# A change to a kernel

A Trainium2 kernel in raw Bass. Each change is traced through the code before it is run; then its result is given, and at the end why.

## The inputs

From the reference program:

~~~python
D_MODEL = 1024
BATCH = 1
SEQ = 1024
DEPTH = 2
DEC_BATCH = 8
DEC_SEQ = 8
PAST_LEN = 2048
PAGE_SIZE = 128
F32 = jnp.float32
N_EVEN = (DEPTH + 1) // 2
N_ODD = DEPTH // 2
GLA_HEADS = 4
GLA_DK = 64
GLA_DV = 128
GLA_GATE_RANK = 16
GLA_TAU = 16.0
GLA_CHUNK = 16
DSA_HEADS = 8
DSA_KV_HEADS = 2
DSA_GROUP = DSA_HEADS // DSA_KV_HEADS
HEAD_DIM = 64
IDX_HEADS = 8
IDX_DIM = 64
DSA_TOPK = 256
DSA_QBLOCK = 128
SWA_HEADS = 16
SWA_KV_HEADS = 4
SWA_GROUP = SWA_HEADS // SWA_KV_HEADS
WINDOW = 128
ROPE_THETA = 150000.0
D_FF = -(-8 * D_MODEL // (3 * 256)) * 256
ALPHA = (2.0 * DEPTH) ** 0.25
BETA = (8.0 * DEPTH) ** -0.25
LN_EPS = 1e-5
RMS_EPS = 1e-6
EVEN_COLS = (GLA_HEADS * GLA_DK, GLA_HEADS * GLA_DK, GLA_HEADS * GLA_DV, GLA_HEADS * GLA_DV, GLA_GATE_RANK,
             DSA_HEADS * HEAD_DIM, DSA_KV_HEADS * HEAD_DIM, DSA_KV_HEADS * HEAD_DIM,
             IDX_HEADS * IDX_DIM, IDX_DIM, IDX_HEADS)
EVEN_MIX = GLA_HEADS * GLA_DV + DSA_HEADS * HEAD_DIM
def setup_inputs(seed: int = 0) -> dict:
    key = jax.random.key(seed)
    ks = iter(jax.random.split(key, 32))
    nrm = lambda shape, scale: jax.random.normal(next(ks), shape, F32) * scale
    n_pages = PAST_LEN // PAGE_SIZE
    n_used = DEC_BATCH * n_pages
    n_pool = n_used + (n_used + 3) // 4
    perm = jax.random.permutation(next(ks), n_pool)
    page_table = perm[:n_used].reshape(DEC_BATCH, n_pages).astype(jnp.int32)
    return {
        "x_prompt": nrm((BATCH, SEQ, D_MODEL), 1.0),
        "x_sample": nrm((DEC_BATCH, DEC_SEQ, D_MODEL), 1.0),
        "cache_k": nrm((N_EVEN, n_pool, PAGE_SIZE, DSA_KV_HEADS, HEAD_DIM), 1.0),
        "cache_v": nrm((N_EVEN, n_pool, PAGE_SIZE, DSA_KV_HEADS, HEAD_DIM), 1.0),
        "cache_idx": nrm((N_EVEN, n_pool, PAGE_SIZE, IDX_DIM), 1.0),
        "state_gla": nrm((N_EVEN, DEC_BATCH, GLA_HEADS, GLA_DK, GLA_DV), 1.0),
        "state_swa_k": nrm((N_ODD, DEC_BATCH, WINDOW, SWA_KV_HEADS, HEAD_DIM), 1.0),
        "state_swa_v": nrm((N_ODD, DEC_BATCH, WINDOW, SWA_KV_HEADS, HEAD_DIM), 1.0),
        "page_table": page_table,
        "w_in_even": nrm((N_EVEN, D_MODEL, sum(EVEN_COLS)), D_MODEL ** -0.5),
        "gla_gate_w2": nrm((N_EVEN, GLA_GATE_RANK, GLA_HEADS * GLA_DK), GLA_GATE_RANK ** -0.5),
        "gla_gate_b": nrm((N_EVEN, GLA_HEADS * GLA_DK), 0.1),
        "gla_norm_g": 1.0 + nrm((N_EVEN, GLA_DV), 0.02),
        "w_out_even": nrm((N_EVEN, EVEN_MIX, D_MODEL), EVEN_MIX ** -0.5 * BETA),
        "w_in_odd": nrm((N_ODD, D_MODEL, sum(ODD_COLS)), D_MODEL ** -0.5),
        "swa_sinks": nrm((N_ODD, SWA_HEADS), 1.0),
        "w_out_odd": nrm((N_ODD, ODD_MIX, D_MODEL), ODD_MIX ** -0.5 * BETA),
        "ffn_w_gu": nrm((DEPTH, D_MODEL, 2 * D_FF), D_MODEL ** -0.5),
        "ffn_w_down": nrm((DEPTH, D_FF, D_MODEL), D_FF ** -0.5 * BETA),
        "ln_g": 1.0 + nrm((DEPTH, 2, D_MODEL), 0.02),
        "ln_b": nrm((DEPTH, 2, D_MODEL), 0.02),
    }
def setup_inputs(seed=0):
    import zlib
    import numpy as np
    out = dict(_drawn_inputs(seed))
    spreads = {}
    factors = {'gla_norm_g': 31.054,
     'swa_sinks': 8.0,
     'cache_k': 4.07,
     'cache_v': 3.288,
     'cache_idx': 3.466}
    for name, (base, spread) in spreads.items():
        noise = np.random.default_rng([zlib.crc32(name.encode()), seed]).standard_normal(out[name].shape)
        drawn = base * np.exp(spread * noise) if base else spread * noise
        out[name] = __import__('jax').numpy.asarray(drawn.astype(out[name].dtype))
    for name, factor in factors.items():
        out[name] = (out[name] * factor).astype(out[name].dtype)
    return out
~~~

## The kernel

This version passes the check below. Parts that the changes do not touch are left out, as marked.

~~~python
from contextlib import ExitStack
import math
import concourse.bass as bass
from concourse import mybir
ALU = mybir.AluOpType
ACT = mybir.ActivationFunctionType
AX_X = mybir.AxisListType.X
F32 = mybir.dt.float32
F32R = mybir.dt.float32r
BF16 = mybir.dt.bfloat16
I32 = mybir.dt.int32
U8 = mybir.dt.uint8
P = 128
D = 1024
KD = D // P
SEQ, DEC_BATCH, DEC_SEQ = 1024, 8, 8
NS = DEC_BATCH * DEC_SEQ
NT = SEQ // P
NTOK = SEQ + NS
TILES = NT + 1
ALPHA = 4.0 ** 0.25
LN_EPS, RMS_EPS = 1e-5, 1e-6
GLA_H, DK, DV, TAU = 4, 64, 128, 16.0
# ... lines 24 to 26 left out
C_GQ, C_GK, C_GV, C_GR, C_GG, C_IK, C_IW, C_DK, C_DV, C_DQ, C_IQ, C_END = (
# ... lines 28 to 47 left out
        at = [eng.value_load(pages[0:1, bass.ds(g * group + (b * PAGES + r), 1)], min_val=0, max_val=n_pool - 1) for r in range(group)]
# ... lines 49 to 71 left out
    def link(ins):
        count[0] += 1
        ins.then_inc(sem, 1)
        eng.wait_ge(sem, count[0])
# ... lines 76 to 79 left out
        ins = nc.vector.tensor_scalar(junk[g], x, cand[:, g:g + 1].bitcast(F32), None, ALU.is_ge, ALU.add, accum_out=cnt[:, g:g + 1])
    link(ins)
    link(nc.vector.tensor_scalar(flip[:, :], cnt[:, :], float(TOPK), -1.0 if b == SIGN_BIT else float(1 << b), ALU.is_lt, ALU.mult))
    link(nc.vector.scalar_tensor_tensor(out=cand[:, :], in0=flip[:, :], scalar=(1 << b) >> 1, in1=cand[:, :],
                                        op0=ALU.bitwise_xor, op1=ALU.bitwise_xor))
# ... lines 85 to 87 left out
    link(nc.vector.tensor_scalar(below, x, thr, None, ALU.is_lt, ALU.add, accum_out=num))
    link(nc.vector.tensor_tensor_scan(count, ones.to_broadcast([P, n]), equal, 0.0, ALU.mult, ALU.add))
    link(nc.vector.scalar_tensor_tensor(out=num, in0=num, scalar=float(TOPK - n), in1=count[:, n - 1:n], op0=ALU.add, op1=ALU.add))
    link(nc.vector.scalar_tensor_tensor(out=equal, in0=count, scalar=num, in1=equal, op0=ALU.is_gt, op1=ALU.mult))
def even_in(nc, st, A, C, O, x_tile, H, Hs):
    dq = halved([by_group(W_DQ)])
    PROJ = [(C_IQ, [(0, W_IQ, NP)]), (C_IQ + NP, [(0, W_IQ + NP, NP)]),
            (C_GG, [(0, W_GG, 16), (C_IK - C_GG, W_IK, 64), (C_IK + 64 - C_GG, W_IK, 72)]),
            (C_GQ, [(0, W_GQ, NP)]), (C_GK, [(0, W_GK, NP)]), (C_GV, [(0, W_GV, NP)]), (C_GV + NP, [(0, W_GV + NP, NP)]),
            (C_GR, [(0, W_GR, NP)]), (C_GR + NP, [(0, W_GR + NP, NP)]),
            (C_DQ, dq[0]), (C_DQ + NP, dq[1]), (C_DK, [(0, W_DK, NP)])]
    NCH, NB, CW, ND, NL = len(PROJ), (TILES + 1) // 2, 9, NT // 2, 8
# ... lines 100 to 108 left out
    for i in range(NT):
        for l in range(NL):
# ... lines 111 to 117 left out
    NB2, NQ = DEC_BATCH // 2, 4
# ... lines 119 to 122 left out
    with ExitStack() as ctx:
# ... lines 124 to 129 left out
        w2, ng = sb("w2", [17, 256]), sb("ng", [P, DV])
        lev, bsel = sb("lev", [P, NL, P], U8), sb("bsel", [NS, 8])
        ps = ctx.enter_context(nc.psum_tensor("ine_ps", [P, 8, 512], F32))
# ... lines 133 to 233 left out
        with ExitStack() as early, nc.Block() as block:
# ... lines 235 to 237 left out
            pages = isb("pages", [1, DEC_BATCH * PAGES], I32)
# ... lines 239 to 252 left out
            ix_in = [isem(f"pages{b}") for b in range(DEC_BATCH)]
# ... lines 254 to 269 left out
            def _(sp):
# ... lines 271 to 277 left out
                for dst, src in ((w2[0:16, :], A["gla_gate_w2"][0]), (w2[16:17, :], A["gla_gate_b"]), (ng[:, :], bcast_rows(A["gla_norm_g"], DV)),
# ... lines 279 to 326 left out
            def _(pe):
                I64 = st.ident[0:NS, 0:NS]
                for i in range(TILES):
                    r = rows(i)
                    pe.wait_ge(x_in[i % 2], 16 * (i // 2 + 1))
                    for h in range(2):
# ... lines 333 to 335 left out
                        for k in range(4):
                            kk = 4 * h + k
                            last = nc.tensor.transpose(ps[:, j % 8, k * P:k * P + r],
                                                       xbuf[0:r, i % 2, kk * P:(kk + 1) * P], st.ident[0:r, 0:r])
# ... lines 340 to 351 left out
                def page_transposes(m):
# ... lines 353 to 360 left out
                    for j in range(4):
                        last = nc.tensor.transpose(work[:, j * P:(j + 1) * P],
                                                   index_slot(p)[:, 4 * c + j, :, :].rearrange("p f d -> p (f d)"), st.ident[:, :])
# ... lines 364 to 493 left out
        gsb = lambda n, s, d=F32: ctx.enter_context(nc.sbuf_tensor(f"gla_{n}", s, d))
        gsem = lambda n: st.sem(f"gla_{n}")
        S = gsb("S", [P, 2, DV])
        SS = stage[:, :, :, :].rearrange("p a b c -> p (a b c)").rearrange("p (b r v) -> p b r v", b=DEC_BATCH, r=2)
        qT, kT = gsb("qT", [P, 2, 2, P]), gsb("kT", [P, 2, 2, P])
        ggT = gsb("ggT", [17, P])
        z, az = gsb("z", [P, 256]), gsb("az", [P, 256])
        z_hi, z_lo = gsb("z_hi", [P, 256], F32R), gsb("z_lo", [P, 256], F32R)
        sums_p, sums_s = gsb("sums", [P, NL + 1, P], F32R), gsb("sums8", [NS, 2, NS], F32R)
        EE = gsb("E", [P, 2, NL + 1, 2, P])
        KQ = gsb("KQ", [P, NL - 1, 2, P])
        flat = KQ[:, :, :, :].rearrange("p l a t -> p (l a t)")
        raw_p = flat[:, 0:(NL + 1) * P].rearrange("p (l t) -> p l t", t=P)
# ... lines 507 to 513 stand in the diff
        t_done, t_act, gg_act = gsem("qk_transposed"), gsem("qk_copied"), gsem("gg_copied")
        gg_done, gg_one, z_done, zm_done = gsem("gg_transposed"), gsem("gate_row_of_ones"), gsem("z_done"), gsem("z_clipped")
        sums_in, sums_ready, lg_done, kq_done, late_done = gsem("sum_matrices_in"), gsem("sum_matrices"), gsem("log_gates"), gsem("keys_queries_mixed"), gsem("late_scaled")
        az_done, ln_done = gsem("az_done"), gsem("ln_done")
# ... lines 518 to 530 stand in the diff
        for i in range(TILES):
            lev0.append(lev0[-1] + lv(i))
        half = lambda h: slice(64 * (h % 2), 64 * (h % 2) + 64)
        def parts(i):
            return ((0, 2), (2, 4), (4, 6), (6, 8), (8, 9)) if i < NT else ((0, 1), (1, 4), (4, 5))
        part0 = [0]
        for i in range(TILES):
# ... lines 538 to 541 left out
        def gate_levels(i, a, b):
            l0, l1 = (NL, NL + 1) if i == NT and a == 4 else (a, b)
            return EE[:, i % 2, l0:l1, :, 0:rows(i)]
        def final_decay(i, p, b):
            t = (rows(i) if i < NT else 8 * b + 8) - 1
            return EE[:, i % 2, NL, p, t:t + 1]
        with nc.Block() as block:
            @block.sync
            def _(sp):
# ... lines 551 to 572 left out
                for hf in range(2):
                    sp.dma_start(SS[64 * hf:64 * hf + 64, :, :, :],
# ... lines 575 to 582 left out
                sp.wait_ge(kv_used, NT + DEC_BATCH)
                for hf in range(2):
                    sp.dma_start(O[11][0].rearrange("b (r f) d v -> f d b r v", f=2)[hf],
                                 SS[64 * hf:64 * hf + 64, :, :, :]).then_inc(s_out, 16)
# ... lines 587 to 590 left out
            def _(pe):
# ... lines 592 to 595 left out
                def gate_inputs(i):
                    r = rows(i)
                    nc.tensor.transpose(misc[0:16, 256:256 + r], tile_of(i)[0:r, C_GG:C_GG + 16], st.ident[0:r, 0:r]).then_inc(gg_done, 1)
# ... lines 599 to 620 left out
                def qk_transposes(i):
                    r, T = rows(i), tile_of(i)
                    pe.wait_ge(az_done, i + 1)
                    pe.wait_ge(zm_done, i + 1)
                    for p in range(2):
                        nc.tensor.transpose(misc[:, p * P:p * P + r], T[0:r, C_GQ + p * P:C_GQ + (p + 1) * P], st.ident[0:r, 0:r])
                        last = nc.tensor.transpose(misc[:, (2 + p) * P:(2 + p) * P + r], T[0:r, C_GK + p * P:C_GK + (p + 1) * P],
                                                   st.ident[0:r, 0:r])
                    last.then_inc(t_done, 1)
                def level(i, l):
                    r, s, g = rows(i), i % 2, lev0[i] + l
                    if g >= 1:
                        pe.wait_ge(lev_used, g)
                    if l == 0:
                        pe.wait_ge(t_act, i + 1)
                        if i >= 1:
                            pe.wait_ge(o_act, i)
                    if l == 1:
                        pe.wait_ge(qk_done, i + 1)
                    if l == 4:
                        pe.wait_ge(late_done, i + 1)
                    for h in range(GLA_H):
                        kk = kT[half(h), s, h // 2, 0:r] if l == 0 else EE[half(h), s, l, h // 2, 0:r]
                        qq = qT[half(h), s, h // 2, 0:r] if l == 0 else EE[half(h), s, l, h // 2, 0:r]
                        last = nc.tensor.matmul(pair[0:r, h % 2, (h // 2) * P:(h // 2) * P + r], kk, qq, start=True, stop=True)
                    last.then_inc(lev_done, 1)
                def kin_transposes(i):
# ... lines 648 to 651 left out
                    for p in range(2):
                        last = nc.tensor.transpose(misc[0:r, p * P:(p + 1) * P], kin[:, p, 0:r], st.ident[:, :])
                    last.then_inc(kt_done, 1)
                def outputs(i):
                    r, T = rows(i), tile_of(i)
                    pe.wait_ge(lev_used, lev0[i + 1])
                    pe.wait_ge(late_done, i + 1)
# ... lines 659 to 673 stand in the diff
                        last = nc.tensor.matmul(bank[half(h), (h // 2) * DV:(h // 2 + 1) * DV], kin_of(h // 2)[:, half(h)],
                                                T[0:rows(i), C_GV + h * DV:C_GV + (h + 1) * DV], start=True, stop=True)
                    last.then_inc(kv_done, 1)
                gate_inputs(0)
                project(HEAD_UNITS[0])
                gates(0)
# ... lines 680 to 684 left out
                for i in range(NT):
                    for l in range(NL):
# ... lines 687 to 698 left out
                        level(i, l)
# ... lines 700 to 702 left out
                    pe.wait_ge(kt_act, i + 1)
                    pe.wait_ge(e_done, part0[i + 2])
                    state_products(i, misc, lambda p: kinT[:, p, :])
                level(NT, 0)
                kin_transposes(NT)
                level(NT, 1)
                pe.wait_ge(late_done, NT + 1)
# ... lines 710 to 730 stand in the diff
                projection = splitting_and_evictions(act, CW, NCH, RING, late_evac)
                def gate_inputs(i):
                    act.wait_ge(gg_done, i + 1)
                    if i >= 1:
                        act.wait_ge(z_done, i)
                    if i == 0:
# ... lines 737 to 747 left out
                def qk_copies(i):
                    r = rows(i)
                    act.wait_ge(t_done, i + 1)
                    if i >= 2:
                        act.wait_ge(lev_used, lev0[i - 1])
                        act.wait_ge(late_done, i - 1)
                        act.wait_ge(kq_done, i - 1)
                    mv = misc.rearrange("p (a t) -> p a t", a=4)
                    nc.scalar.mul(qT[:, i % 2, :, 0:r], mv[:, 0:2, 0:r], DK ** -0.5)
# ... lines 757 to 761 left out
                            act.wait_ge(lev_used, lev0[i - 1])
                        act.wait_ge(x_done, part0[i] + n + 1)
                        nc.scalar.activation(gate_levels(i, a, b), exponents_of(i, a, b), ACT.Exp, scale=1 / TAU).then_inc(e_done, 1)
                def output_copies(i):
                    r = rows(i)
                    act.wait_ge(o_done, i + 1)
# ... lines 768 to 774 stand in the diff
                def output_squares(i):
                    r = rows(i)
                    act.wait_ge(o_act, i + 1)
                    for h in range(GLA_H):
                        ins = nc.scalar.activation(junk[0:r, :], o_sb[0:r, h % 2, h // 2, :], ACT.Square, accum_out=ssq[0:r, h:h + 1])
                        if h < GLA_H - 1:
                            link(ins)
# ... lines 782 to 798 left out
                for i in range(NT):
                    for l in range(NL):
# ... lines 801 to 818 left out
                            nc.scalar.preload_act_table(ACT.Exp)
                            if i >= 1:
                                inverse_rms(i - 1)
                        if l in PARTS_AT:
                            decays(i + 1, *PARTS_AT[l])
                output_copies(NT - 1)
                output_squares(NT - 1)
# ... lines 826 to 834 stand in the diff
                inverse_rms(NT)
            @block.gpsimd
            def _(pool):
                projection = low_parts(pool, nc.gpsimd.tensor_tensor, CW, NCH, RING)
                def gate(i):
                    r = rows(i)
                    pool.wait_ge(silu_done, i + 1)
                    g4 = tile_of(i)[0:r, C_GR:C_GR + 512].rearrange("p (h v) -> p h v", h=4)
                    nc.gpsimd.tensor_tensor(g4, g4, ng[0:r, :].unsqueeze(1).to_broadcast([r, 4, DV]), ALU.mult).then_inc(gate_done, 1)
                def mix(i):
                    r = rows(i)
                    pool.wait_ge(t_act, i + 1)
                    if i >= 1:
                        pool.wait_ge(late_done, i)
                    else:
                        pool.wait_ge(sums_ready, 2)
                    for l in range(1, lv(i)):
                        L = 2 ** (l - 1)
                        halves = lambda x: x.rearrange("p a (b f t) -> p a b f t", f=2, t=L)
                        to = halves(KQ[:, l - 1, :, 0:r])
                        nc.gpsimd.tensor_copy(to[:, :, :, 0, :], halves(kT[:, i % 2, :, 0:r])[:, :, :, 0, :])
                        ins = nc.gpsimd.tensor_copy(to[:, :, :, 1, :], halves(qT[:, i % 2, :, 0:r])[:, :, :, 1, :])
# ... lines 857 to 859 left out
                for i in range(NT):
                    for l in range(NL):
# ... lines 862 to 869 left out
                for b in range(DEC_BATCH):
                    nc.gpsimd.tensor_scalar(kinTb[0:NS, b, :, :], kinT[0:NS, :, :], bsel[0:NS, b:b + 1], None,
                                            ALU.mult).then_inc(kb_done, 1)
            @block.vector
            def _(dve):
# ... lines 875 to 889 left out
                def scaled(i):
                    r, E = rows(i), EE[:, i % 2]
                    dve.wait_ge(e_done, part0[i] + 2)
                    dve.wait_ge(kq_done, i + 1)
                    dve.wait_ge(t_act, i + 1)
                    nc.vector.tensor_tensor(kin[:, :, 0:r], E[:, 0, :, 0:r], kT[:, i % 2, :, 0:r], ALU.mult)
                    nc.vector.tensor_tensor(E[:, 1:4, :, 0:r], E[:, 1:4, :, 0:r], KQ[:, 0:3, :, 0:r], ALU.mult).then_inc(qk_done, 1)
                def late_scaled(i):
                    r, E = rows(i), EE[:, i % 2]
# ... lines 899 to 905 stand in the diff
                    if g >= 1:
                        dve.wait_ge(lev_used, g)
                    for hf in range(2):
                        ins = nc.vector.copy_predicated(
                            A_sb[0:r, hf, :, 0:r], lev[0:r, l:l + 1, 0:r].to_broadcast([r, 2, r]),
                            pair[0:r, hf, 0:2 * P].rearrange("s (h t) -> s h t", h=2)[:, :, 0:r])
                    ins.then_inc(lev_used, 1)
                def decay_state(i, state, b, bank):
                    for p in range(2):
                        ins = nc.vector.scalar_tensor_tensor(
                            out=state[:, p, :], in0=state[:, p, :], scalar=final_decay(i, p, b),
                            in1=bank[:, p * DV:(p + 1) * DV], op0=ALU.mult, op1=ALU.add)
                    ins.then_inc(kv_used, 1)
                def mean_square(i):
                    r = rows(i)
                    dve.wait_ge(sq_done, i + 1)
                    nc.vector.tensor_scalar(ssq[0:r, :], ssq[0:r, :], 1.0 / DV, RMS_EPS, ALU.mult, ALU.add).then_inc(ms_done, 1)
                def gated_output(i):
                    r, T = rows(i), tile_of(i)
                    dve.wait_ge(rs_done, i + 1)
                    dve.wait_ge(gate_done, i + 1)
                    for h in range(GLA_H):
                        gr = T[0:r, C_GR + h * DV:C_GR + (h + 1) * DV]
                        ins = nc.vector.scalar_tensor_tensor(out=gr, in0=o_sb[0:r, h % 2, h // 2, :], scalar=rs[0:r, h:h + 1],
                                                             in1=gr, op0=ALU.mult, op1=ALU.mult)
                    ins.then_inc(y_done, 1)
                link(nc.vector.memset(A_sb[:, :, :, :], 0.0))
# ... lines 933 to 940 left out
                for i in range(NT):
                    for l in range(NL):
                        if l == 3:
                            log_gates(i + 1)
                        take_level(i, l)
                        if l == 1:
                            clip(i + 1)
# ... lines 948 to 953 stand in the diff
                    dve.wait_ge(kv_done, i + 1)
                    dve.wait_ge(o_done, i + 1)
                    decay_state(i, S, 0, misc)
                link(nc.vector.memset(A_sb[0:NS, :, :, 0:NS], 0.0))
                take_level(NT, 0)
                late_scaled(NT)
                mean_square(NT - 1)
                for l in range(1, lv(NT)):
                    take_level(NT, l)
# ... lines 963 to 969 stand in the diff
                        gated_output(NT)
                dve.wait_ge(y_done, TILES)
def dsa_out(nc, st, A, C, O, YTs, hT, bias_ahead, KI, KT, IKT, heads_T, lent, causal):
    HEADS = [(kv, g) for g in range(4) for kv in range(2)]
    NH, PAIRS, NO, RING_T, RING_X = len(HEADS), len(HEADS) // 2, TILES, 4, 4
    W0, KI0 = C_GR, C_IK
    S0, RING_Q, RING_B = 2 + AHEAD, 3, 2 + AHEAD
    T_GR, T_DQ, T_END = 0, 512, 1024
# ... lines 978 to 997 left out
        plan, at, spent, given = {}, 0, 0.0, 0.0
# ... lines 999 to 1030 left out
    with ExitStack() as ctx:
# ... lines 1032 to 1044 left out
        IQ = sb("IQ", [P, RING_Q, 512])
        identb = sb("identb", [P, P], BF16)
        Pb, PT = sb("P", [P, 2, SEQ]), sb("PT", [P, 2, NT, P])
# ... lines 1048 to 1051 left out
        ps = ctx.enter_context(nc.psum_tensor("dsa_ps", [P, 8, 512], F32))
# ... lines 1053 to 1061 left out
        o_done, y_done = sem("o_done"), sem("y_done")
# ... lines 1063 to 1065 left out
        half = lambda kv: slice(64 * kv, 64 * kv + 64)
# ... lines 1067 to 1076 left out
        with nc.Block() as block:
# ... lines 1078 to 1115 left out
            def _(pe):
# ... lines 1117 to 1120 left out
                def query_transposes(name):
                    kind, s = name
                    if kind == "iq":
                        T = IQ[:, s % RING_Q, :]
                        pe.wait_ge(iq_in[s % RING_Q], 16)
                    else:
                        T = tile(s)[:, T_DQ:T_DQ + 512]
                        wait_tile(pe, s)
                    slot_free(name)
                    for g in range(4):
                        last = nc.tensor.transpose(bank(name)[:, g * P:(g + 1) * P], T[:, g * P:(g + 1) * P], st.ident[:, :])
# ... lines 1132 to 1147 left out
                def dots(u):
                    _, t, h, c = u
                    n = min(512, (t + 1) * P - 512 * c)
                    nc.tensor.matmul(ps[:, dot_bank[u], 0:n], iqT[half(h % 2), h // 2, :],
                                     IKT[half(h % 2), 512 * c:512 * c + n], start=True, stop=True).then_inc(dot_done, 1)
                def scores(n):
# ... lines 1154 to 1167 left out
                    for c, (c0, w) in enumerate(cut):
                        for kv in range(2):
                            last = nc.tensor.matmul(ps[:, 2 * kv + c, 0:w], qTs[i % 2][half(kv), m, :],
                                                    KT[half(kv), c0:c0 + w], start=False, stop=True)
                            if c == len(cut) - 1:
                                last.then_inc(s_done, 1)
                def transpose_probs(i, n):
                    a = i * NH + n
                    pe.wait_ge(e_done, a + 1)
                    for c in range(ptg(i)):
                        slot_free(("p", i, n, c))
                        for j in range(4 * c, min(4 * c + 4, BLOCK[i] + 1)):
                            last = nc.tensor.transpose(bank(("p", i, n, c))[:, (j % 4) * P:(j % 4 + 1) * P],
                                                       Pb[:, a % 2, j * P:(j + 1) * P], st.ident[:, :])
                        last.then_inc(t_done, 1)
                def values(i, n):
# ... lines 1184 to 1192 left out
                    last.then_inc(o_done, 1)
                def x_transposes(j):
                    r = rows(out_tile[j])
                    pe.wait_ge(norm_done, j + 1)
                    for hf in range(2):
                        slot_free(("x", j, hf))
                        for k in range(4):
                            kk = 4 * hf + k
                            last = nc.tensor.transpose(bank(("x", j, hf))[:, k * P:k * P + r],
                                                       X[0:r, j % RING_X, kk * P:(kk + 1) * P], st.ident[0:r, 0:r])
                        last.then_inc(t_done, 1)
                def y_transposes(i):
                    T = tile(i)
                    pe.wait_ge(y_done, i + 1)
                    for hf in range(2):
                        slot_free(("y", i, hf))
                        for k in range(4):
                            c0 = (T_GR, T_DQ)[hf] + k * P
                            last = nc.tensor.transpose(bank(("y", i, hf))[:, k * P:(k + 1) * P], T[:, c0:c0 + P], st.ident[:, :])
# ... lines 1212 to 1250 left out
            def _(act):
# ... lines 1252 to 1279 left out
                def copy_probs(i, n):
                    a = i * NH + n
                    if a >= 2:
                        act.wait_ge(o_done, a - 1)
# ... lines 1284 to 1378 left out
            def _(dve):
                link = chained(dve, dch)
                link(nc.vector.tensor_scalar(identb[:, :], st.ident[:, :], NEG, None, ALU.mult))
# ... lines 1382 to 1431 left out
                def scaled_outputs(i):
                    T = tile(i)
                    dve.wait_ge(e_done, (i + 1) * NH)
                    link(nc.vector.reciprocal(rs[:, :], sm[:, i % 2, :]))
                    dve.wait_ge(o_done, (i + 1) * NH)
                    for kv in range(2):
                        ins = nc.vector.tensor_tensor(
                            T[:, T_DQ + kv * 256:T_DQ + (kv + 1) * 256].rearrange("p (g d) -> p g d", g=4),
# ... lines 1440 to 1471 left out
def dsa_sample(nc, st, A, C, O, Hs, XT, bias_ahead, KI, prompt_KT, IKT, heads_T, lent, causal):
# ... lines 1473 to 1478 left out
    NB, NP_ = DEC_BATCH, DEC_BATCH // 2
    scr_y = nc.dram_tensor("scratch_y", (NS, 512), F32, kind="Internal").ap()
    n_pool = A["cache_k"].shape[1]
    with ExitStack() as ctx:
# ... lines 1483 to 1496 left out
        Pb, PT = sb("P", [P, LK]), sb("PT", [P, PAGES + 1, P])
# ... lines 1498 to 1503 left out
        ps = ctx.enter_context(nc.psum_tensor("smp_ps", [P, 8, 512], F32))
# ... lines 1505 to 1516 left out
        o_done, y_done, y_out, y_in, yt_done, yt_copied = (sem("o"), sem("y"), sem("y_out"), sem("y_in"),
# ... lines 1518 to 1535 left out
        with nc.Block() as block:
# ... lines 1537 to 1573 left out
            def _(pe):
                I64 = st.ident[0:NS, 0:NS]
# ... lines 1576 to 1581 left out
                for f in range(2):
                    for t in range(4):
                        last = nc.tensor.transpose(ps[:, 3 + f, t * P:(t + 1) * P], KI[:, 4 * f + t, 0:P], st.ident[:, :])
                    last.then_inc(ix_done, 1)
                for a in range(AHEAD):
                    for g in range(4):
                        last = nc.tensor.transpose(ps[:, 5 + a, g * P:(g + 1) * P], IQ[:, a, g * P:(g + 1) * P], st.ident[:, :])
# ... lines 1589 to 1609 left out
                def keys_T(p):
                    for b in (2 * p, 2 * p + 1):
                        pe.wait_ge(k_in[b % 4], 16 * PAGES * (b // 4 + 1))
                        for q in range(4):
# ... lines 1614 to 1616 left out
                            for j in range(4):
                                last = nc.tensor.transpose(ps[:, 5 + g % 2, j * P:(j + 1) * P], Kp[b % 4][:, 4 * q + j, :],
                                                           st.ident[:, :])
# ... lines 1620 to 1624 left out
                for p in range(NP_):
# ... lines 1626 to 1645 left out
                    for c in range(5):
# ... lines 1647 to 1649 left out
                        for j in range(4 * c, min(4 * c + 4, PAGES + 1)):
                            n = P if j < PAGES else DEC_SEQ
                            last = nc.tensor.transpose(ps[0:n, 5 + g % 2, (j % 4) * P:(j % 4 + 1) * P],
                                                       Pb[:, j * P:j * P + n], st.ident[:, :])
                        last.then_inc(pt_done, 1)
                    if p == NP_ - 1:
                        pe.wait_ge(more_in, 32)
                        for a in range(2):
                            for g in range(4):
                                last = nc.tensor.transpose(ps[:, 2 + a, g * P:(g + 1) * P], IQ[:, a, g * P:(g + 1) * P], st.ident[:, :])
# ... lines 1660 to 1671 left out
                    last.then_inc(o_done, 1)
# ... lines 1673 to 1691 left out
                for f in range(2):
                    pe.wait_ge(pt_copied, 5 * NP_)
                    for t in range(4):
                        last = nc.tensor.transpose(ps[:, 5 + f, t * P:(t + 1) * P], KI[:, 4 * f + t, W_KI:W_KI + P], st.ident[:, :])
# ... lines 1696 to 1702 left out
            def _(act):
# ... lines 1704 to 1717 left out
                for d, (a, h, c) in enumerate(dots):
# ... lines 1719 to 1725 left out
                    if d == ONE - 1:
                        act.wait_ge(weights, 1)
                        for hh in range(8):
                            nc.scalar.activation(diag[:, hh, :], st.ident[:, :], ACT.Copy, scale=iws[:, 1, hh:hh + 1]).then_inc(diag_made, 1)
# ... lines 1730 to 1740 left out
                for p in range(NP_):
# ... lines 1742 to 1751 left out
                    if p >= 1:
                        act.wait_ge(o_done, p)
# ... lines 1754 to 1765 left out
                for h in range(8):
                    nc.scalar.activation(first_diag[:, h, :], st.ident[:, :], ACT.Copy, scale=iws[:, AHEAD, h:h + 1]).then_inc(fd_made, 1)
# ... lines 1768 to 1785 left out
            def _(dve):
# ... lines 1787 to 1832 left out
                for p in range(NP_):
# ... lines 1834 to 1843 left out
                    dve.wait_ge(o_done, p + 1)
# ... lines 1845 to 1852 left out
    def __init__(self, st, ctx, tag, l, which, X, A, order=tuple(range(TILES))):
# ... lines 1854 to 1900 left out
def ffn_up(nc, st, w, tag, q, side):
    S_B11, S_B21, S_T1, S_T2, S_T3, S_T4, S_B22 = range(7)
    X_A11, X_A12, X_S1, X_S2, X_S3, X_A22, X_S4 = range(7)
    CR, CW = 3, 256
# ... lines 1905 to 1908 left out
    with ExitStack() as ctx:
# ... lines 1910 to 1922 left out
        pair = sb("pair", [P, CR, CW])
        ps = ctx.enter_context(nc.psum_tensor(f"{tag}_ps", [P, 6, 512], F32))
# ... lines 1925 to 1953 left out
        def t_sums(j):
            b = j % 2
            b11, b21, b12, b22 = raw[:, b, 0, 0:KH, :], raw[:, b, 0, KH:KD, :], raw[:, b, 1, 0:KH, :], raw[:, b, 1, KH:KD, :]
            T = lambda s: w_t[:, b, s, :, :]
            return [(T(S_T1), b12, b11), (T(S_T2), b22, T(S_T1)), (T(S_T3), b22, b12), (T(S_T4), b21, T(S_T2))]
# ... lines 1959 to 1971 left out
        with nc.Block() as block:
            @block.sync
            def _(sp):
                def store_sums(i, which):
                    for q in which if 0 <= i < PAIRS else ():
                        (c, h), m = PAIR_ORDER[q], PER_PAIR * i + q
                        sp.wait_ge(pair_made, m + 1)
                        sp.dma_start(st.pair_dram[c, i, :, CW * h:CW * h + CW], pair[:, m % CR, :]).then_inc(pair_out[m % CR], 16)
# ... lines 1980 to 2107 left out
            def _(pool):
                def pair_sums(i, which):
                    for q in which if 0 <= i < PAIRS else ():
# ... lines 2111 to 2121 left out
                        nc.gpsimd.tensor_tensor(pair[:, m % CR, :], x, y, sign).then_inc(pair_made, 1)
# ... lines 2123 to 2223 left out
def ffn_down(nc, st, A, l, tag, XT, y_out, a_out, pairs_out):
# ... lines 2225 to 2261 left out
    def place_add(key, tile, half):
        nonlocal count
        add_before[key] = touched.get((tile, half), 0)
        count += 1
        add_at[key] = touched[(tile, half)] = count
# ... lines 2267 to 2275 left out
    with ExitStack() as ctx:
# ... lines 2277 to 2285 left out
        ps = ctx.enter_context(nc.psum_tensor(f"{tag}_ps", [P, 8, 512], F32))
# ... lines 2287 to 2293 left out
        w_sum_done, late_done = sem("w_sum_done"), sem("a_sum_done")
# ... lines 2295 to 2302 left out
        with nc.Block() as block:
# ... lines 2304 to 2378 left out
            def _(pe):
# ... lines 2380 to 2400 left out
                def transposes(i):
                    pe.wait_ge(ln.norm_done, ln.pos[i] + 1)
                    for h in range(2):
# ... lines 2404 to 2408 left out
                        for k in range(4):
                            kk = 4 * h + k
                            last = nc.tensor.transpose(ps[:, j % 2, k * P:k * P + r], X[0:r, i, kk * P:(kk + 1) * P],
                                                       st.ident[0:r, 0:r])
# ... lines 2413 to 2444 left out
            def _(act):
                def split(n):
# ... lines 2447 to 2453 left out
                    if n in late_at:
                        act.wait_ge(late_done, late_at[n] + 1)
# ... lines 2456 to 2527 left out
            def _(pool):
                for n in range(STEPS):
# ... lines 2530 to 2534 left out
                    if n in late_at:
# ... lines 2536 to 2538 left out
                        nc.gpsimd.tensor_tensor(a_raw[:, n % RA, :], a_last[:, hx, kx, :], a_last[:, hy, ky, :],
                                                sign).then_inc(late_done, 1)
# ... lines 2541 to 2547 left out
            def _(dve):
# ... lines 2549 to 2590 left out
                nc.vector.tensor_tensor(fold[:, :], st.ident[:, 0:NS], st.ident[:, NS:P], ALU.add).then_inc(fold_made, 1)
# ... lines 2592 to 2640 left out
def odd_in_projection(nc, st, A, C, w, XT, H, window):
    tag = "ino"
    chunks = halved(ODD_CHUNKS)
    NCH, NB = len(chunks), (TILES + 1) // 2
# ... lines 2645 to 2655 left out
        ps = ctx.enter_context(nc.psum_tensor(f"{tag}_ps", [P, 8, 512], F32))
# ... lines 2657 to 2781 left out
def swa_out(nc, st, A, C, O, H, YTs, hT):
    NU, NO = 4, TILES
    out_tile = [NT] + list(range(NT))
    half = lambda v: slice(64 * v, 64 * v + 64)
# ... lines 2786 to 2806 left out
    with ExitStack() as ctx:
# ... lines 2808 to 2812 left out
        KT, qT = sb("KT", [P, 2, SEQ]), sb("qT", [P, 2, 8, P])
# ... lines 2814 to 2816 left out
        Pb, PT, YT = sb("P", [P, 2, 4, 2 * P]), sb("PT", [P, 2, 8, P]), sb("YT", [P, 2, KD, P])
        ps = ctx.enter_context(nc.psum_tensor("odd_ps", [P, 8, 512], F32))
# ... lines 2819 to 2824 left out
        o_done, y_done, mm_done, added = sem("o"), sem("y"), sem("mm_done"), sem("added")
# ... lines 2826 to 2837 left out
        with nc.Block() as block:
# ... lines 2839 to 2865 left out
            def _(pe):
# ... lines 2867 to 2870 left out
                def q_and_k(i):
                    T = H[:, i, :]
                    if i >= 2:
                        pe.wait_ge(s_done, NU * (i - 1))
                    for hf in range(2):
                        slot_free(("q", i, hf))
                        for j in range(4):
                            last = nc.tensor.transpose(bank(("q", i, hf))[:, j * P:(j + 1) * P],
                                                       T[:, SQ + (4 * hf + j) * P:SQ + (4 * hf + j + 1) * P], st.ident[:, :])
                        last.then_inc(t_done, 1)
                    slot_free(("k", i))
                    for m in range(2):
                        last = nc.tensor.transpose(bank(("k", i))[:, m * P:(m + 1) * P],
                                                   T[:, SK + m * P:SK + (m + 1) * P], st.ident[:, :])
                    last.then_inc(t_done, 1)
                def scores(i, u):
# ... lines 2887 to 2899 left out
                    for g2 in range(2):
                        for v in range(2):
                            last = nc.tensor.matmul(o2[v][:, g2 * w:(g2 + 1) * w], qT[half(v), i % 2, 4 * m + 2 * b + g2, :],
# ... lines 2903 to 2915 left out
                def values(i, u):
# ... lines 2917 to 2929 left out
                    last.then_inc(o_done, 1)
# ... lines 2931 to 2994 left out
            def read_probs(eng, op, i, u, v):
                U, n = NU * i + u, 2 * blocks(i)
                if U >= 2:
                    eng.wait_ge(o_done, U - 1)
# ... lines 2999 to 3076 left out
            def _(dve):
# ... lines 3078 to 3104 left out
                def normalise(i, m):
# ... lines 3106 to 3110 left out
                    dve.wait_ge(o_done, NU * i + 2 * m + 2)
# ... lines 3112 to 3166 left out
def swa_sample(nc, st, A, O, H, XT, window):
    NB, NK = DEC_BATCH, P + DEC_SEQ
    Kb, Vb, band_f, sink = window
    T = H[:, NT, :]
    with ExitStack() as ctx:
# ... lines 3172 to 3178 left out
        Pb, PT = sb("P", [P, NB, NK]), sb("PT", [P, NB, P])
        PTn = sb("PTn", [DEC_SEQ, NB, P])
        ps = ctx.enter_context(nc.psum_tensor("sws_ps", [P, 8, 512], F32))
        vn_in, ready, dch = sem("v_new_in"), sem("ready"), sem("dve_step")
        q_done, q_copied, k_done, k_copied = sem("qT"), sem("qT_copied"), sem("kT"), sem("kT_copied")
        s_done, m_done, e_done, pt_done, pt_copied = sem("scores"), sem("max"), sem("probs"), sem("pT"), sem("pT_copied")
        p_scaled, o_done, y_act, y_dve, stored = sem("p_scaled"), sem("o"), sem("y_act"), sem("y_dve"), sem("stored")
        def score(b, n=NK):
            return ps[:, b // 3, (b % 3) * NK:(b % 3) * NK + n]
        with nc.Block() as block:
            @block.sync
            def _(sp):
                for b in range(NB):
                    sp.dma_start(Vn[:, b, :], T[8 * b:8 * b + 8, SV:SV + 256]).then_inc(vn_in, 16)
                for o, src, c in ((O[12], A["state_swa_k"], SK), (O[13], A["state_swa_v"], SV)):
                    sp.dma_start(o[0, :, 0:P - DEC_SEQ].rearrange("b w k d -> b (w k d)"),
                                 src[0, :, DEC_SEQ:P].rearrange("b w k d -> b (w k d)")).then_inc(stored, 16)
                    for b in range(NB):
                        sp.dma_start(o[0, b, P - DEC_SEQ:P].rearrange("w k d -> w (k d)"), T[8 * b:8 * b + 8, c:c + 256]).then_inc(stored, 16)
                sp.wait_ge(stored, 32 + 32 * NB)
            @block.tensor
            def _(pe):
# ... lines 3201 to 3232 left out
                for b in range(NB):
# ... lines 3234 to 3238 left out
                    if b % 4 == 3:
                        last.then_inc(o_done, 1)
# ... lines 3241 to 3248 left out
            def _(act):
# ... lines 3250 to 3276 left out
                act.wait_ge(o_done, 1)
# ... lines 3278 to 3280 left out
            def _(dve):
# ... lines 3282 to 3300 left out
                dve.wait_ge(o_done, 2)
# ... lines 3302 to 3311 left out
def rest(nc, st, A, C, O, hT, hs):
    def y_rows(t0, t1):
        both = ((0, SEQ, O[0][0]), (SEQ, NTOK, O[1].rearrange("b s d -> (b s) d")))
# ... lines 3315 to 3318 left out
    with ExitStack() as mix:
        H = mix.enter_context(nc.sbuf_tensor("H1", [P, TILES, SCOLS], F32))
# ... lines 3321 to 3334 left out
class State:
# ... lines 3336 to 3351 left out
    def sbuf(self, name, shape, dt=F32):
        return self.ctx.enter_context(self.nc.sbuf_tensor(name, shape, dt))
def build(nc, A, C, O):
    with ExitStack() as ctx:
        st = State(nc, ctx)
        st.ident = st.sbuf("ident", [P, P])
        s_c = st.sem("const_in")
        with nc.Block() as block:
            @block.sync
            def _(sp):
                sp.dma_start(st.ident[:, :], C["ident"]).then_inc(s_c, 16)
# ... lines 3363 to 3368 left out
        with ExitStack() as mix:
            Hs = mix.enter_context(nc.sbuf_tensor("Hs", [P, C_END], F32))
            with ExitStack() as mixp:
                H = mixp.enter_context(nc.sbuf_tensor("H", [P, NT, C_DK], F32))
# ... lines 3373 to 3377 left out
            KT, IKT = (ys.enter_context(nc.sbuf_tensor(f"prompt_{n}", [P, SEQ], F32, side="right")) for n in ("KT", "IKT"))
# ... lines 3379 to 3404 left out
    sums = [s > t]
    for n in range(7):
        L = 2 ** n
        same, first = s // (2 * L) == t // (2 * L), t // L % 2 == 0
# ... lines 3409 to 3411 left out
    one = (s // 8 == t // 8)[0:64, 0:64]
# ... lines 3413 to 3418 left out
    for pair in range(4):
# ... lines 3420 to 3423 left out
    for pair in range(4):
# ... lines 3425 to 3458 left out
~~~

## The check

Each version is built for the chip and then run in the instruction-level simulator with its race detector on. The run must end, and the outputs must be finite and agree with the reference within bounds. A version can fail by a data race, a semaphore race, a deadlock, NaN or inf, wrong values, a read of memory that it has not written, or a refusal by the build. The simulator fills memory that was never written with NaN and refuses most reads of bytes that still belong to an earlier tile.

## Change 1, to the kernel above

~~~diff
--- before.py
+++ after.py
@@ -507,7 +507,9 @@
         raw_s = flat[0:NS, (NL + 1) * P:(NL + 2) * P].rearrange("p (l t) -> p l t", t=NS)
         A_sb = gsb("A", [P, 2, 2, P])
         qin, kin, kinT = gsb("qin", [P, 2, 2, P]), gsb("kin", [P, 2, P]), gsb("kinT", [P, 2, P])
-        oT, o_sb = KQ[:, 4, :, :].rearrange("p a (h t) -> p a h t", h=2), gsb("o", [P, 2, 2, DV])
+        qin_at = KQ[:, 3:NL - 1, :, :].rearrange("p l a t -> p (l a t)").rearrange("p (a x) -> p a x", a=2)
+        qin_of = qin_at.rearrange("p a (b t) -> p a b t", b=DEC_BATCH)
+        o_sb = gsb("o", [P, 2, 2, DV])
         ssq, rs = gsb("ssq", [P, 4]), gsb("rs", [P, 4])
         junk = gsb("junk", [P, DV])
         pair, misc = ps[:, 5:7, :], ps[:, 7, :]
@@ -518,13 +520,17 @@
         x_done, e_done, qk_done = gsem("exponents_done"), gsem("exp_done"), gsem("scaled_done")
         lev_done, lev_used = gsem("level_done"), gsem("level_used")
         kt_done, kt_act = gsem("kin_transposed"), gsem("kin_copied")
-        o_done, o_act, ot_done, ot_act = gsem("o_done"), gsem("o_copied"), gsem("oT_done"), gsem("oT_copied")
+        o_done, o_act = gsem("o_done"), gsem("o_copied")
         kv_done, kv_used = gsem("kv_done"), gsem("kv_used")
         sq_done, ms_done, rs_done, y_done = gsem("sq_done"), gsem("ms_done"), gsem("rs_done"), gsem("y_done")
         silu_done, gate_done = gsem("silu_done"), gsem("gate_done")
         dch, ach, kb_done = gsem("dve_step"), gsem("act_step"), gsem("kin_masked")
         ss_in, s_out, h_saved = gsem("sample_state_in"), gsem("state_out"), gsem("h_saved")
         kinTb = EE[:, (NT + 1) % 2]
+        def heads_out(i, hf):
+            return pair[:, hf, 0:2 * DV].rearrange("p (a v) -> p a v", a=2) if i < NT else ps[:, hf:4:2, 0:DV]
+        def batch_bank(b):
+            return ps[:, 4 + b % 4, :]
         def lv(i):
             return NL if i < NT else 4
         lev0 = [0]
@@ -659,15 +665,17 @@
                     if i >= 1:
                         pe.wait_ge(kv_used, i)
                     for h in range(GLA_H):
-                        o = pair[0:r, h % 2, (h // 2) * DV:(h // 2 + 1) * DV]
-                        nc.tensor.matmul(o, A_sb[0:r, h % 2, h // 2, 0:r], T[0:r, C_GV + h * DV:C_GV + (h + 1) * DV],
-                                         start=True, stop=False)
+                        o = heads_out(i, h % 2)[0:r, h // 2, :]
+                        last = nc.tensor.matmul(o, A_sb[0:r, h % 2, h // 2, 0:r], T[0:r, C_GV + h * DV:C_GV + (h + 1) * DV],
+                                                start=(i < NT), stop=(i == NT))
                         if i < NT:
                             last = nc.tensor.matmul(o, qin[half(h), i % 2, h // 2, 0:r], S[half(h), h // 2, :],
                                                     start=False, stop=True)
-                        else:
-                            last = nc.tensor.matmul(o, oT[:, h % 2, h // 2, :], st.ident[:, :], start=False, stop=True)
                     last.then_inc(o_done, 1)
+                def batch_outputs(h):
+                    o = heads_out(NT, h % 2)[0:NS, h // 2, :]
+                    for b in range(DEC_BATCH):
+                        nc.tensor.matmul(o, qin_of[half(h), h // 2, b, :], SS[half(h), b, h // 2, :], start=(b == 0), stop=False)
                 def state_products(i, bank, kin_of):
                     T = tile_of(i)
                     for h in range(GLA_H):
@@ -710,21 +718,16 @@
                 pe.wait_ge(late_evac, NB * (NCH - CW))
                 pe.wait_ge(ss_in, 32)
                 for h in range(GLA_H):
-                    for b in range(DEC_BATCH):
-                        last = nc.tensor.matmul(ps[:, 4 * (h % 2), (h // 2) * NS + 8 * b:(h // 2) * NS + 8 * b + 8],
-                                                SS[half(h), b, h // 2, :], qin[half(h), NT % 2, h // 2, 8 * b:8 * b + 8],
-                                                start=True, stop=True)
+                    batch_outputs(h)
                     if h < GLA_H - 2:
                         level(NT, 2 + h)
-                last.then_inc(ot_done, 1)
-                pe.wait_ge(ot_act, 2)
                 outputs(NT)
                 pe.wait_ge(kt_act, NT + 1)
                 for b in range(DEC_BATCH):
                     pe.wait_ge(kb_done, b + 1)
                     if b >= 4:
                         pe.wait_ge(kv_used, NT + b - 3)
-                    state_products(NT, ps[:, b % 4, :], lambda p: kinTb[0:NS, b, p, :])
+                    state_products(NT, batch_bank(b), lambda p: kinTb[0:NS, b, p, :])
             @block.scalar
             def _(act):
                 link = chained(act, ach)
@@ -768,7 +771,7 @@
                     if i >= 1:
                         act.wait_ge(y_done, i)
                     for hf in range(2):
-                        ins = nc.scalar.copy(o_sb[0:r, hf, :, :], pair[0:r, hf, 0:2 * DV].rearrange("p (a v) -> p a v", a=2))
+                        ins = nc.scalar.copy(o_sb[0:r, hf, :, :], heads_out(i, hf)[0:r, :, :])
                         if hf == 0:
                             link(ins)
                     ins.then_inc(o_act, 1)
@@ -826,9 +829,6 @@
                 kin_copy(NT)
                 log_mean_square(NT - 1)
                 inverse_rms(NT - 1)
-                act.wait_ge(ot_done, 1)
-                for hf in range(2):
-                    nc.scalar.copy(oT[:, hf, :, :], ps[:, 4 * hf, 0:2 * NS].rearrange("p (h t) -> p h t", h=2)).then_inc(ot_act, 1)
                 output_copies(NT)
                 output_squares(NT)
                 log_mean_square(NT)
@@ -899,7 +899,13 @@
                     dve.wait_ge(e_done, part0[i + 1])
                     if i < NT:
                         nc.vector.tensor_tensor(E[:, 4:NL, :, 0:r], E[:, 4:NL, :, 0:r], KQ[:, 3:NL - 1, :, 0:r], ALU.mult)
-                    nc.vector.tensor_tensor(qin[:, i % 2, :, 0:r], E[:, NL, :, 0:r], qT[:, i % 2, :, 0:r], ALU.mult).then_inc(late_done, 1)
+                        nc.vector.tensor_tensor(qin[:, i % 2, :, 0:r], E[:, NL, :, 0:r], qT[:, i % 2, :, 0:r], ALU.mult).then_inc(late_done, 1)
+                        return
+                    by_batch = lambda x: x.rearrange("p a (b t) -> p a b t", b=DEC_BATCH)
+                    own = qin_at[:, :, 0:(DEC_BATCH - 1) * (NS + 8)].rearrange("p a (b x) -> p a b x", x=NS + 8)[:, :, :, 0:8]
+                    e, q, n = by_batch(E[:, NL, :, 0:r]), by_batch(qT[:, i % 2, :, 0:r]), DEC_BATCH - 1
+                    nc.vector.tensor_tensor(own, e[:, :, 0:n, :], q[:, :, 0:n, :], ALU.mult)
+                    nc.vector.tensor_tensor(qin_of[:, :, n, 8 * n:8 * n + 8], e[:, :, n, :], q[:, :, n, :], ALU.mult).then_inc(late_done, 1)
                 def take_level(i, l):
                     r, g = rows(i), lev0[i] + l
                     dve.wait_ge(lev_done, g + 1)
@@ -948,6 +954,9 @@
                             if i >= 1:
                                 mean_square(i - 1)
                             late_scaled(i)
+                        elif l == 2 and i == NT - 1:
+                            dve.wait_ge(late_done, NT)
+                            link(nc.vector.memset(qin_at[:, :, :], 0.0))
                         elif l == 5 and i >= 1:
                             gated_output(i - 1)
                     scaled(i + 1)
@@ -963,7 +972,7 @@
                 gated_output(NT - 1)
                 for b in range(DEC_BATCH):
                     dve.wait_ge(kv_done, NT + 1 + b)
-                    decay_state(NT, SS[:, b], b, ps[:, b % 4, :])
+                    decay_state(NT, SS[:, b], b, batch_bank(b))
                     if b == 2:
                         mean_square(NT)
                     elif b == 6:
~~~

### Trace

1. The hunks, in order.
- Setup: `oT` (KQ block 4) goes. `qin_at` and `qin_of` are views of KQ blocks 3 to 6.
- Names: semaphores `ot_done` and `ot_act` go; `heads_out` and `batch_bank` arrive.
- PE `outputs`: target by `heads_out`, flags `start=(i < NT), stop=(i == NT)`; identity matmul dropped; `batch_outputs` added.
- PE tail: `batch_outputs` replaces the oT products; `state_products` moves from banks 0-3 to 4-7.
- ACT: `output_copies` reads `heads_out`; the oT copies go.
- DVE: `late_scaled(NT)` writes `qin_at` in two instructions; a memset of `qin_at` is added at i = 7, l = 2; `decay_state` reads `batch_bank(b)`.

2. View arithmetic. KQ is [128, 7, 2, 128]. Blocks 3:7 hold 4*256 = 1024 contiguous elements, at flat 768 to 1791. `qin_at` is [128, 2, 512] and `qin_of` is [128, 2, 8, 64]. Batch b's own tokens within its 64 columns start at 64b + 8b = 72b. `own` takes 0:504 as 7 groups of 72, first 8 of each: 72b for b = 0..6. The last write is `qin_of[:, :, 7, 56:64]`, at 504:512. All eight are right and none overlap.

3. Who zeroes the remaining columns? `link(nc.vector.memset(qin_at[:, :, :], 0.0))` covers all 1024 elements on all partitions. Could its `dve.wait_ge(late_done, NT)` precede the eighth increment? By the line numbers, 946 is `if l == 1:` and 947 is `clip(i + 1)`. The context `if i >= 1:` / `late_scaled(i)` has clip's indentation, so `late_scaled(7)` runs at l = 1 and the memset at l = 2. Increments from i = 0..7 make 8 = NT. The wait can be met, and `late_scaled(NT)` comes after the loop.

4. Does the memset race with KQ's users? `late_scaled(7)` reads KQ[3:7]; the late_done wait closes that. Pool's `mix(7)` writes all seven blocks, but `scaled(7)` waited `kq_done` 8 before. `mix(8)` has `lv(NT)` = 4, so l = 1..3 writes KQ[0:3] only, and `scaled(8)` reads KQ[0:3]. `raw_p` and `raw_s` (flat 0 to 1280) alias KQ, but they are the raw sum matrices. The first `mix` waits `sums_ready` 2 before overwriting them, long before this memset.

5. DVE ordering after the memset. The Trainium skill warns that DVE's per-op DRAIN does not make a same-engine read-after-write safe; the pair here is a write-after-write. `link` waits for the memset's completion before the next DVE instruction, so the two partial writes land on finished zeros. Those two writes touch disjoint bytes; the second carries `late_done`, its ninth increment. Strict FIFO places the first write ahead of it. Inputs: `e_done` is waited for all parts of NT, and qT slot 0 is covered by `t_act` 9 in `scaled(8)`.

6. Operand shapes. `own` is [128, 2, 7, 8] with steps 512, 72, 1; e and q are [128, 2, 7, 8] with steps 128, 8, 1. That is three free dims beside the partition, which matches the three 3-D patterns the skill gives for tensor_tensor. All start at partition 0 in SBUF. The second write has shape [128, 2, 8] on each operand.

7. `heads_out(NT, hf)` is `ps[:, hf:4:2, 0:DV]`: hf = 0 gives banks 0, 2; hf = 1 gives banks 1, 3. Head h therefore lands in bank h, a bank per head. In `batch_outputs`, lhsT is [64, 64] and rhs `SS[half(h), b, h // 2, :]` is [64, 128], both on the same 64 partitions; output is [64, 128]. b = 0 starts and b = 1..7 accumulate. The A_sb product later adds with start False, since bits are set on quadrants 0 and 1 for those columns. No other start touches banks 0-3 in between: levels 2 and 3 write banks 5 and 6. For i < NT, start is True and stop False, as before.

8. Values. Old: oT[v, t] = sum over d of S[d, v] q[d, t], transposed by the identity. New: o[t, v] as a sum over b, where tokens outside batch b have zero columns. Same result. SS is read before decay: `decay_state(NT, ...)` waits for kv_done, which PE raises after all `batch_outputs`. `pe.wait_ge(ss_in, 32)` stands before the first read.

9. Does PE read `qin_of` after it is ready? `pe.wait_ge(late_done, NT + 1)` stands in the retained tail ahead of the loop, and `outputs` repeats it. Later writers of KQ[3:7] do not appear.

10. Row tiles. Heads 1 and 3 accumulate from partitions 64-127, then A_sb from partitions 0-63 into the same bank. The skill says different row tiles may not access one bank at the same time. For head 3, the products for heads 0, 1 and 2 stand between, all on the A_sb row tile, and run one after another; bank 3's last batch product finishes before its A_sb product. Head 1 is further apart still. An overlap is not reached.

11. Are banks 0-3 free? `pe.wait_ge(late_evac, NB * (NCH - CW))` precedes; the removed code wrote bank 0 right there and banks 0-3 soon after. The interior of the eviction code is left out; the count is NB * (NCH - CW) = 5*3 = 15 evictions, all of the late chunks.

12. State products in banks 4-7. Bank 4 formerly took oT at an earlier point than this one. Banks 5 and 6: DVE's last read is level 3 of NT, closed by `pe.wait_ge(lev_used, lev0[i + 1])` in `outputs(NT)`. ACT's reads of prompt outputs close at `level(NT, 0)` with o_act 8. Bank 7: `kv_used` 8 in `outputs(NT)` closes the last prompt state read, and `kt_act` NT + 1 closes kin's copy. Reuse at b = 4 waits kv_used NT + 1, the release of b = 0; b = 7 waits NT + 4, the release of b = 3. ACT copying banks 0-3 meanwhile shares no bank with PE or DVE.

13. Removed waits. `ot_done` and `ot_act` leave both producer and consumer. ACT goes from `inverse_rms(NT - 1)` to `output_copies(NT)`, which waits o_done 9. PE needs DVE's levels and late_done; DVE needs lev_done, sq_done and kv_done. None needs the removed copy, so no cycle appears. `kinTb` is EE slot 1, not slot 0, so its masking by Pool does not touch E for NT.

14. ACT's copy reads [64, 2, 128] over two banks into `o_sb[0:r, hf, :, :]`, same shape; the skill says one instruction may read several PSUM banks. No SBUF is added.

15. The riskiest access is PE's read of the zero-padded KQ blocks, closed by the linked memset and `late_done` NT + 1. Remaining doubt lies in the stepped slice `hf:4:2` and the omitted eviction lines. The forecast is a pass.

Verdict before the run: it passes the check (chance of passing: 86 in 100).

### Result

The version failed with a data race.

~~~text
PsumBankConflict: PSUM bank conflict (core 0): PE WRITE(ine_ps) and the earlier PE WRITE(ine_ps) both use PSUM bank 3, partitions 0-31, and nothing orders them: the earlier instruction is PE instruction #3421 and engine PE is only synchronized with PE instructions through #3405. PSUM collision: two Tensor Engine matmuls from different row tiles (stationary operands at SBUF partitions 64 and 0, tiling mode 64x64) write the same PSUM bank quadrant (partitions 0-63 and 0-63) without ordering. The PE array runs different row tiles of one tiling mode concurrently; on trn2 this is NRT error 1004 (PSUM_COLLISION) at 4 or more fp32 columns per matmul and silently wrong sums at 1-2 columns.
Prior Instruction I-5735 :  PE Matmult out=[dt.float32@ine_ps_set+1536:[[4096, 64], [1, 128]]] in=[dt.float32@ine_stage_set+132992:[[2048, 64], [1, 128]], dt.float32@gla_KQ_set+116416:[[1792, 64], [1, 64]]] start_tensor_calc=False stop_tensor_calc=False tile_size=(64, 64) tile_position=(64, 0) 
Current Instruction I-5742 :  PE Matmult out=[dt.float32@ine_ps_set+1536:[[4096, 64], [1, 128]]] in=[dt.float32@Hs_set+896:[[2968, 64], [1, 128]], dt.float32@gla_A_set+384:[[512, 64], [1, 64]]] start_tensor_calc=False stop_tensor_calc=True tile_size=(64, 64) tile_position=(0, 0)  update:S[gla_o_done]++1
~~~

## Trying a fix

Bank 3 is offset 1536 of `ine_ps`. Prior I-5735 is `batch_outputs(3)` at b = 7: KQ offset 116416 is partition 64 plus 768 + 512 + 448, row tile 64. Current I-5742 is head 3's `A_sb` product (offset 384), row tile 0. The 16 products of heads 2 and 3 separate #3421 from #3405, the last product of `level(NT, 3)`, which `outputs(NT)` covers through its `lev_used` wait. Step 10 saw this pair but took intervening products for a wait; row tiles run concurrently. The change's loop puts head 3 after the last level. Heads 1 and 3 must both precede a level whose release is awaited. Taking heads 1, 3, 0, 2 supplies that without a new semaphore; heads 0 and 2 share row tile 0 with `A_sb`. Head 1 was already covered.

~~~diff
--- before.py
+++ after.py
@@ -718,8 +718,8 @@
                 pe.wait_ge(late_evac, NB * (NCH - CW))
                 pe.wait_ge(ss_in, 32)
-                for h in range(GLA_H):
+                for n, h in enumerate((1, 3, 0, 2)):
                     batch_outputs(h)
-                    if h < GLA_H - 2:
-                        level(NT, 2 + h)
+                    if n < GLA_H - 2:
+                        level(NT, 2 + n)
                 outputs(NT)
                 pe.wait_ge(kt_act, NT + 1)
~~~

Both row-tile-64 groups now precede `level(NT, 3)`, so the existing chain `lev_done`, `take_level`, `lev_used` covers them before any `A_sb` product. Levels still run as 2, then 3, with unchanged counts, and no SBUF or semaphore is added. Each bank keeps its own start and accumulation order. What remains is a later fault the first one hid, such as the two-bank copy or state products in banks 4 to 7; their printed waits look sufficient. Chance of passing: 88 in 100.

The patched version passed the check.

The run confirms that putting heads 1 and 3 before `level(NT, 3)` removes the report; the patched version was not run on a chip. It cures the fault: the existing `lev_done` to `lev_used` chain orders both groups before `outputs(NT)`, and nothing of the change is given up. "Heads 1 and 3 must both precede a level" is too strong: a semaphore on head 3's last batch product, awaited before `outputs(NT)`, is another place to mend.

## Why change 1 failed

The deciding rule, in the message and on the Trainium skill's PSUM page, is that different row tiles of one tiling mode may not write one bank quadrant unordered. Before the change, head 3's batch products went to bank 4, away from `pair`, and `pe.wait_ge(ot_act, 2)` followed them.

Chip harm is unclear. The message cites error 1004, but the TensorE page says matmuls start and end in program order, and three `A_sb` products stand between.

The trace in hindsight. Step 10 went wrong: "An overlap is not reached." The PSUM page it cited asks software for synchronization, and `batch_outputs` has no `then_inc`. Walking back from `outputs(NT)` would have shown which level `lev_used` reaches, and that `if h < GLA_H - 2:` issues it before heads 2 and 3.

The same step excused head 1 as "further apart still"; what orders head 1 is that `lev_used` wait, not distance. The patched version gives head 3 the same protection.

Step 13 checked the removal of `ot_act` only for deadlock, not for the ordering it gave. Step 15 then placed the risk in the KQ read and the remaining doubt in the slice and the omitted lines, and so forecast a pass; the fault lay in the printed matmuls of step 10.

To carry over. When matmuls of different row tiles of one tiling mode write one PSUM bank quadrant, accumulating or not, find the completion wait or explicit drain between them and trace which PE instruction it reaches; intervening matmuls do not count as one.
